# A change to a kernel

A Trainium2 kernel in raw Bass. Each change is traced through the code before it is run; then its result is given, and at the end why.

## The inputs

From the reference program:

~~~python
D_MODEL = 1024
BATCH = 1
SEQ = 512
DEPTH = 1
CHUNK = 64
EPS = 1e-6
GMLP_BLOCK = 128
GMLP_GROUPS = 4
GMLP_GROUP_DIM = 128
GMLP_WIDTH = GMLP_GROUPS * GMLP_GROUP_DIM
HG_HEADS = 8
HG_DK = 128
HG_DV = D_MODEL // HG_HEADS
HG_WIDTH = HG_HEADS * HG_DK
HG_VWIDTH = HG_HEADS * HG_DV
N_BRANCH = 2
D_FF = 4 * D_MODEL
IN_SPLITS = (GMLP_WIDTH, GMLP_WIDTH, HG_WIDTH, HG_WIDTH, HG_VWIDTH, HG_VWIDTH, D_MODEL, D_MODEL)
IN_COLS = sum(IN_SPLITS)
DEPTH_2 = 2
N_A = DEPTH_2 // 2
N_B = DEPTH_2 - N_A
N_HEADS = 16
HEAD_DIM = D_MODEL // N_HEADS
CONV_W = 3
D_FF_2 = 2816
Q_BLOCK = 128
_drawn_inputs = setup_inputs
def setup_inputs(seed=0):
    out = dict(first_inputs(seed))
    for name, value in second_inputs(seed + 1).items():
        if name != "x":
            out[name + "_2"] = value
    return out
def setup_inputs(seed=0):
    import zlib
    import numpy as np
    out = dict(_drawn_inputs(seed))
    spreads = {}
    factors = {'gmlp_ln_g': 3.265,
     'gmlp_ln_b': 8.0,
     'gmlp_bs': 2.757,
     'hg_norm_g': 2.942,
     'attn_norm_2': 3.383,
     'ffn_norm_2': 5.384,
     'kv_norm_2': 28.985,
     'k_norm_2': 31.997,
     'q_norm_2': 27.439}
    for name, (base, spread) in spreads.items():
        noise = np.random.default_rng([zlib.crc32(name.encode()), seed]).standard_normal(out[name].shape)
        drawn = base * np.exp(spread * noise) if base else spread * noise
        out[name] = __import__('jax').numpy.asarray(drawn.astype(out[name].dtype))
    for name, factor in factors.items():
        out[name] = (out[name] * factor).astype(out[name].dtype)
    return out
~~~

## The kernel

This version passes the check below. Parts that the changes do not touch are left out, as marked.

~~~python
from contextlib import ExitStack, contextmanager
import numpy as np
import concourse.bass as bass
from concourse import mybir
P = 128
SEQ = 512
D = 1024
DT = D // P
GROUPS = 4
HEADS_H = 8
D_FF1 = 4 * D
FF1_CHUNKS = D_FF1 // D
D_FF2 = 2816
FF2_TILES = D_FF2 // P
FF2_CHUNKS = (8, 8, 6)
HEADS_A = 16
HEAD_DIM = 64
EPS = 1e-6
BLK = SEQ // P
HALVES = (64, 32, 16, 8, 4, 2, 1)
LEVELS = len(HALVES)
NEG = -1e30
EXP_AND_LOG = 6
ARENA = 17328
RING = 3
FEED = 2
FILL = {0: [("zu", i) for i in range(4)], 8: [("gb", 6), ("gb", 7), ("upa", 0), ("upa", 1), ("upa", 2)]}
# ... lines 28 to 31 left out
ORDER = [("zv", i) for i in range(4)]
# ... lines 33 to 40 left out
AT = {key: i for i, key in enumerate(ORDER)}
START = {name: i for (name, n), i in AT.items() if n == 0}
N_PANELS = len(ORDER)
LEVEL_GROUPS = ((0, 1), (2, 3), (4, 5), (6,))
GROUPS_L = len(LEVEL_GROUPS)
CONST_COLS, LATE_COLS, PARAM_COLS = {}, {}, {}
# ... lines 47 to 51 left out
N_CONST = _at
LATE = _at = CONST_COLS["reset"][0]
# ... lines 54 to 56 left out
N_LATE = _at - LATE
# ... lines 58 to 64 left out
N_PARAM = _at
# ... lines 66 to 68 left out
HID_HEADS, HID_MIX, HID_FF1, HID_CONV, HID_FFN0, HID_ATTN, HID_FFN1 = 0, 8, 16, 48, 56, 78, 86
class Steps:
    def __init__(self, eng, sem):
        self.eng, self.sem, self.n = eng, sem, 0
    def done(self, ins):
        ins.then_inc(self.sem, 1)
        self.n += 1
        return ins
    def wait(self):
        self.eng.wait_ge(self.sem, self.n)
def build(nc, xT, panels, const, late, param, rows, ws, outT):
    F, R, BF = mybir.dt.float32, mybir.dt.float32r, mybir.dt.bfloat16
    ALU, AX = mybir.AluOpType, mybir.AxisListType
    ACT = mybir.ActivationFunctionType
    ctx = ExitStack()
    with ctx:
        def sb(name, shape, dt=F):
            return ctx.enter_context(nc.sbuf_tensor(name, shape, dt))
        def sem(name):
            return ctx.enter_context(nc.semaphore(name))
# ... lines 89 to 94 left out
        b_hi = sb("b_hi", [P, DT, SEQ], R)
        b_lo = sb("b_lo", [P, DT, SEQ], R)
        A, B = (a_hi, a_lo), (b_hi, b_lo)
# ... lines 98 to 104 left out
        def c(name):
            a, n = (CONST_COLS if name in CONST_COLS else LATE_COLS)[name]
            return consts[:, a:a + n]
        def gain(name, i=0):
            a, _ = PARAM_COLS[name]
            return params[:, a + i:a + i + 1]
        used = [0]
        def take(*shape):
            n = int(np.prod(shape))
            a = used[0]
            used[0] += n
            assert used[0] <= ARENA, used[0]
            v = arena[:, a:a + n]
            if len(shape) == 2:
                v = v.rearrange("p (a n) -> p a n", a=shape[0])
            return v
# ... lines 121 to 158 left out
        OFF_P = [0, 128, 384, 768]
        OFF_T = [0, 5 * P, 8 * P, 4 * P]
        q_raw, q_n, q_sq, o_all = take(SEQ), take(SEQ), take(SEQ), take(SEQ)
        q_inv = q_sq
        prob, prob_t = [take(1280) for _ in range(2)], take(2, 1280)
        row_neg, row_sum, row_inv = take(2 * BLK), take(2 * BLK), take(2 * BLK)
        logit, logit_a, log_c = (prob_t[:, 0, 0:SEQ], prob_t[:, 0, SEQ:2 * SEQ], prob_t[:, 1, 0:SEQ])
        gate, gate_l = squares, sum_sq
        forget = gm_hi[:, 0, :]
        ps = ctx.enter_context(nc.psum_tensor("ps", [P, 8, SEQ], F))
# ... lines 169 to 175 left out
        x_high, x_low = sem("x_high"), sem("x_low")
        hid_high, hid_low = sem("hid_high"), sem("hid_low")
        squared, summed = sem("squared"), sem("summed")
        sums_ready, sums_read, root_ready = sem("sums_ready"), sem("sums_read"), sem("root_ready")
# ... lines 180 to 193 left out
            "level_made", "level_taken", "kv_made", "states_done"))
        scores_clear = sem("scores_clear")
        spans_done, decays_done, queries_decayed = (sem(n) for n in ("spans_done", "decays_done", "queries_decayed"))
        o_made, o_squared, y_b, cum_done = sem("o_made"), sem("o_squared"), sem("y_b"), sem("cum_done")
        cum_keyed = sem("cum_keyed")
        relu_done, conv_done, silu_done, hid_raw = (sem(n) for n in (
            "relu_done", "conv_done", "silu_done", "hid_raw"))
        k_squared, k_normed, v_copied, v_spread = (sem(n) for n in (
            "k_squared", "k_normed", "v_copied", "v_spread"))
        l_abs, l_log, log_done, forget_high, forget_done = (sem(n) for n in (
            "l_abs", "l_log", "log_done", "forget_high", "forget_done"))
        scored, maxed, exped, scaled, turned_p, copied_even, copied_odd, attended, attn_read = (sem(n) for n in (
            "scored", "maxed", "exped", "scaled", "turned_p", "copied_even", "copied_odd", "attended", "attn_read"))
        q_squared, q_normed, gate_log, gate_arg, gate_done = (sem(n) for n in (
            "q_squared", "q_normed", "gate_log", "gate_arg", "gate_done"))
        def bank_of(p):
            return p if p < GROUPS else p % 2
        def even(buf):
            return buf.rearrange("p (j c n) -> p j c n", j=BLK // 2, c=2)[:, :, 0, :]
        def odd(buf):
            return buf.rearrange("p (j c n) -> p j c n", j=BLK // 2, c=2)[:, :, 1, :]
        def odd_back(buf):
            return buf.rearrange("p (j c n) -> p j c n", j=BLK // 2, c=2)[:, :, 1, ::-1]
        def halves_of(buf):
            return [buf[:, i * SEQ // 2:(i + 1) * SEQ // 2].rearrange("p (j n) -> p j n", j=BLK // 2) for i in (0, 1)]
        block = ctx.enter_context(nc.Block())
        S = START
        SCORES = {(0, 3): (2, 0), (0, 2): (3, 0), (0, 0): (3, 384), (0, 1): (4, 0),
                  (1, 3): (5, 0), (1, 2): (6, 0), (1, 0): (6, 384), (1, 1): (7, 0)}
        SCORE_ORDER = [(side, b) for b in (3, 2, 0, 1) for side in (0, 1)]
        SOFTMAX_ORDER = [(0, 3), (1, 3), (0, 2), (0, 0), (1, 2), (1, 0), (0, 1), (1, 1)]
        SCORES_BEFORE = (1, 2, 5, 5, 6, 6, 7, 8)
        MAXIMA_BEFORE = (1, 2, 4, 4, 6, 6, 7, 8)
        TURNED = [(2, [(0, 0, 0)]), (3, [(0, 3, 0), (0, 1, P)]), (5, [(1, 0, 0)]), (6, [(1, 3, 0), (1, 1, P)]),
                  (7, [(0, 2, 0), (1, 2, 2 * P)])]
        def half_of(side):
            return slice(side * HEAD_DIM, (side + 1) * HEAD_DIM)
        @block.sync
        def _(sp):
            def load(p):
                if p >= RING:
                    sp.wait_ge(w_low, p - RING + 1)
                sp.dma_start(w_raw[:, p % RING, :], panels[p]).then_inc(w_in[p % RING], 16)
            sp.dma_start(params[:], param).then_inc(param_in, 16)
            for m in range(DT):
                sp.dma_start(x[:, m, :], xT[m]).then_inc(x_in[m], 16)
                if m < 2:
                    load(m)
# ... lines 242 to 259 left out
        def _(pool):
            def low(p):
                if p >= N_PANELS:
                    return
                pool.wait_ge(w_high, p + 1)
                if p >= RING:
                    pool.wait_ge(made, p - RING + 1)
                nc.gpsimd.tensor_tensor(w_lo[:, p % RING, :], w_raw[:, p % RING, :], w_hi[:, p % RING, :].bitcast(F),
                                        ALU.subtract).then_inc(w_low, 1)
            for p in range(N_PANELS):
                low(p)
        @block.scalar
        def _(act):
            steps = Steps(act, act_steps)
            def high(p):
                if p >= N_PANELS:
                    return
                act.wait_ge(w_in[p % RING], 16 * (p // RING + 1))
                if p >= RING:
                    act.wait_ge(made, p - RING + 1)
                nc.scalar.copy(w_hi[:, p % RING, :], w_raw[:, p % RING, :]).then_inc(w_high, 1)
            def split(dst, src, scale=None):
                return nc.scalar.activation(dst, src, ACT.Copy, scale=1.0 if scale is None else scale)
            def load_exp_and_log():
                act.add_instruction(mybir.InstLoadActFuncSet(
                    name=nc.get_next_instruction_name(), act_func_set_id=EXP_AND_LOG, ins=[], outs=[]))
            def root(r, src, inv_n, dst):
                act.wait_ge(sums_ready, r + 1)
                nc.scalar.activation(dst, src, ACT.Ln, bias=c("eps"), scale=inv_n).then_inc(sums_read, 1)
                act.wait_ge(sums_read, r + 1)
                nc.scalar.activation(dst, dst, ACT.Exp, scale=-0.5).then_inc(root_ready, 1)
            def stream_root(r):
                load_exp_and_log()
                root(r, ps[:, 7, :], 1.0 / D, inv_rms[:, :])
            def log_sigmoid_part(dst, src, done):
                steps.done(nc.scalar.activation(dst, src, ACT.Abs))
                steps.wait()
                steps.done(nc.scalar.activation(dst, dst, ACT.Exp, scale=-1.0))
                steps.wait()
                nc.scalar.activation(dst, dst, ACT.Ln, bias=1.0).then_inc(done, 1)
            def square_x(s, m):
                if s > 0 or m >= 2:
                    act.wait_ge(summed, 8 * s + m - 1)
                nc.scalar.activation(squares[:, m % 2, :], x[:, m, :], ACT.Square).then_inc(squared, 1)
            def split_x(m, name, to):
                split(to[0][:, m, :], x[:, m, :], gain(name, m)).then_inc(x_high, 1)
# ... lines 306 to 316 left out
            def gelu(t, panel):
                act.wait_ge(evicted, AT[panel] + 1)
                nc.scalar.activation(t, t, ACT.Gelu).then_inc(gelu_done, 1)
# ... lines 320 to 326 left out
            def norm_gmlp():
                act.wait_ge(ln_var, BLK)
                steps.done(nc.scalar.activation(ln_root[:, :], ln_mv[:, :, 1], ACT.Ln, bias=c("eps")))
                steps.wait()
                nc.scalar.activation(ln_inv[:, :], ln_root[:, :], ACT.Exp, scale=-0.5).then_inc(ln_rooted, 1)
            def split_gmlp(groups):
                for gr in groups:
                    act.wait_ge(y_a, gr + 1)
                    split(gm_hi[:, gr, :], zu[:, gr, :]).then_inc(gm_high, 1)
            def head(h, a):
# ... lines 337 to 399 left out
                if a is not None:
                    act.wait_ge(y_b, a + 1)
                    split(b_hi[:, a, :], o_tmp[:, :]).then_inc(hid_high, 1)
                for e in range(1, len(fill)):
                    high(p + 6 + e)
# ... lines 405 to 414 left out
            for m in range(DT):
                act.wait_ge(y_mixed, m + 1)
                if m == 0:
                    act.wait_ge(made, AT["gb", 7] + 1)
                split(a_hi[:, m, :], y[:, m, :]).then_inc(hid_high, 1)
            def residual(p0, s, name, to):
                for m in range(DT):
                    high(p0 + m + FEED)
                    act.wait_ge(evicted, p0 + m + 1)
                    square_x(s, m)
                    split_x(m, name, to)
            residual(S["out1"], S_FFN, "norm_ffn", B)
            def ff1_up(ch):
                p0 = S["ff1"] + 16 * ch
                for m in range(DT):
                    high(p0 + m + FEED)
                    if ch == 0 and m == 0:
                        stream_root(R_FFN)
                    act.wait_ge(hid_raw, 8 * ch + (m + 1))
                    split(a_hi[:, m, :], relu_sq[:, m % 2, :]).then_inc(hid_high, 1)
            for ch in range(FF1_CHUNKS):
                ff1_up(ch)
# ... lines 437 to 459 left out
            for m in range(DT):
# ... lines 461 to 463 left out
                act.wait_ge(hid_raw, m + (8 * FF1_CHUNKS + 1))
                split(a_hi[:, m, :], conv_o[:, m % 2, :]).then_inc(hid_high, 1)
            residual(S["out2"], S_FFN0, "ffn_0", B)
            def ffn(l):
                base = S[f"ffn_{l}"]
                raw0 = 8 * FF1_CHUNKS + DT + l * FF2_TILES
                p0, t0 = base, 0
                for n, size in enumerate(FF2_CHUNKS):
                    for m in range(size):
                        p = p0 + 2 * m
                        high(p + FEED)
                        if n == 0 and m == 0:
                            stream_root(R_FFN1 if l else R_FFN0)
                        act.wait_ge(conv_done, m + (l * FF2_TILES + t0 + 1))
                        nc.scalar.activation(conv_u[:, m % 2, :], conv_u[:, m % 2, :],
                                             ACT.Silu).then_inc(silu_done, 1)
                        high(p + FEED + 1)
                        act.wait_ge(hid_raw, m + (raw0 + t0 + 1))
                        split((b_hi if l else a_hi)[:, m, :], conv_o[:, m % 2, :]).then_inc(hid_high, 1)
                    p0 += 2 * size
                    t0 += size
                    if n == len(FF2_CHUNKS) - 1 and l == 0:
                        residual(p0, S_ATTN1, "kv", B)
                    else:
                        for m in range(DT):
                            high(p0 + m + FEED)
                    p0 += DT
            ffn(0)
            def root_k(m):
                if m > 0:
                    act.wait_ge(k_normed, m)
                root(R_K + m, ps[:, 7, :], 1.0 / HEAD_DIM, k_inv[:, :])
            for m in range(DT):
                high(S["k"] + m + FEED)
                if m == 0:
                    stream_root(R_ATTN1)
# ... lines 500 to 503 left out
            for m in range(DT):
                high(S["v"] + m + FEED)
                if m == 0:
                    root_k(DT - 1)
# ... lines 508 to 511 left out
                split_x(m, "attn_1", A)
            high(S["f"] + FEED)
            act.wait_ge(l_abs, 1)
            steps.done(nc.scalar.activation(logit_a, logit_a, ACT.Exp, scale=-1.0))
            steps.wait()
            nc.scalar.activation(logit_a, logit_a, ACT.Ln, bias=1.0).then_inc(l_log, 1)
            def forget_rows():
                act.wait_ge(log_done, 1)
                split(forget, log_c).then_inc(forget_high, 1)
            def softmax(a):
                for (side, b), before in zip(SOFTMAX_ORDER, MAXIMA_BEFORE):
                    bk, at = SCORES[side, b]
                    act.wait_ge(maxed, a * 2 * BLK + before)
                    nc.scalar.activation(prob[side][:, OFF_P[b]:OFF_P[b] + P * (b + 1)], ps[:, bk, at:at + P * (b + 1)],
                                         ACT.Exp, bias=row_neg[:, side * BLK + b:side * BLK + b + 1],
                                         accum_out=row_sum[:, side * BLK + b:side * BLK + b + 1]).then_inc(exped, 1)
            def copy_prob(a):
                for side in range(2):
                    act.wait_ge(turned_p, a * len(TURNED) + 2 * side + 1)
                    nc.scalar.copy(prob_t[:, side, 0:SEQ], ps[:, 5 if side else 2, :]).then_inc(copied_even, 1)
                act.wait_ge(turned_p, a * len(TURNED) + 5)
                nc.scalar.copy(prob_t[:, :, OFF_T[2]:], ps[:, 7, :].rearrange("p (s n) -> p s n", s=2)).then_inc(copied_even, 1)
            def pair(m, a):
                p = S["qg"] + 2 * m if m is not None else None
                if m is not None:
                    high(p + FEED)
                if a is not None:
                    softmax(a)
                if m is not None:
                    act.wait_ge(evicted, p + 1)
                    nc.scalar.activation(q_sq[:, :], q_raw[:, :], ACT.Square).then_inc(q_squared, 1)
                    high(p + FEED + 1)
                    root(R_Q + m, ps[:, 4, :], 1.0 / HEAD_DIM, q_inv[:, :])
                if a is not None:
                    copy_prob(a)
                if m == 0:
                    forget_rows()
                if m is not None:
                    act.wait_ge(evicted, p + 2)
                    log_sigmoid_part(gate_l[:, :], gate[:, m % 2, :], gate_log)
                    act.wait_ge(gate_arg, m + 1)
                    nc.scalar.activation(gate[:, m % 2, :], gate_l[:, :], ACT.Exp).then_inc(gate_done, 1)
                if a is not None:
                    act.wait_ge(attn_read, a + 1)
                    split(b_hi[:, a, :], o_all[:, :]).then_inc(hid_high, 1)
            for m in range(DT):
                pair(m, m - 1 if m > 0 else None)
            high(S["out3"] + FEED)
            pair(None, DT - 1)
            for m in range(DT):
                if m > 0:
                    high(S["out3"] + m + FEED)
                act.wait_ge(evicted, S["out3"] + m + 1)
                square_x(S_FFN1, m)
                split_x(m, "ffn_1", A)
            ffn(1)
        @block.vector
        def _(dve):
            v = nc.vector
            steps = Steps(dve, dve_steps)
            def link(ins):
                steps.done(ins)
                steps.wait()
            def bank(p):
                return ps[:, bank_of(p), :]
            def wait_made(p):
                dve.wait_ge(made, p + 1)
            def scale_out(dst, p):
                wait_made(p)
                return v.tensor_tensor(dst, bank(p), inv_rms[:, :], ALU.mult)
            def wait_root(r):
                dve.wait_ge(root_ready, r + 1)
# ... lines 584 to 597 left out
            def low_x(n, m, name, to):
                dve.wait_ge(x_high, 8 * n + m + 1)
                v.scalar_tensor_tensor(to[1][:, m, :], x[:, m, :], gain(name, m), to[0][:, m, :].bitcast(F),
                                       ALU.mult, ALU.subtract).then_inc(x_low, 1)
            def low_hid(count, m, src, to):
                dve.wait_ge(hid_high, count)
                v.tensor_tensor(to[1][:, m, :], src, to[0][:, m, :].bitcast(F),
                                ALU.subtract).then_inc(hid_low, 1)
            def residual(p0, s, n, name, to):
                for m in range(DT):
                    wait_made(p0 + m)
                    if s == S_FFN:
                        dve.wait_ge(x_again[m], 16)
                    v.tensor_tensor(x[:, m, :], x[:, m, :], bank(p0 + m), ALU.add).then_inc(evicted, 1)
                    if s is not None:
                        sum_squares(s, m)
                    low_x(n, m, name, to)
# ... lines 615 to 626 left out
            def layer_norm(b):
                v.tensor_scalar(vn[:, b, :], ps[:, 2 + b, :], ln_mv[:, b, 0:1], ln_inv[:, b:b + 1],
                                ALU.subtract, ALU.mult).then_inc(v_normed, 1)
            def gmlp_bias():
                dve.wait_ge(ws_summed, 1)
                for gr in range(GROUPS):
                    at = slice(gr * P, (gr + 1) * P)
                    steps.done(v.scalar_tensor_tensor(mix_bias[:, at], ps[:, 7, at], gain("ln_b", gr), rows_sb[:, at],
                                                      ALU.mult, ALU.add))
                steps.wait()
            def gmlp_stats():
                for b in range(BLK):
                    dve.wait_ge(v_turned, b + 1)
                    link(v.bn_stats(ln_stats[:, b, :], ps[:, 2 + b, :]))
                    v.bn_aggr(ln_mv[:, b, :], ln_stats[:, b, :]).then_inc(ln_var, 1)
            def gmlp_out(gr):
                dve.wait_ge(mixed, gr + 1)
                bias = mix_bias[:, gr * P:(gr + 1) * P].unsqueeze(1).broadcast_to([P, BLK, P])
                v.scalar_tensor_tensor(zv[:, gr, :].rearrange("p (b n) -> p b n", b=BLK),
                                       ps[:, 2 + gr, :].rearrange("p (b n) -> p b n", b=BLK),
                                       gain("ln_g", gr), bias, ALU.mult, ALU.add).then_inc(mixed_read, 1)
            def gmlp_gate(gr):
                dve.wait_ge(mixed_read, gr + 1)
                dve.wait_ge(gelu_done, GROUPS + gr + 1)
                v.tensor_tensor(zu[:, gr, :], zu[:, gr, :], zv[:, gr, :], ALU.mult).then_inc(y_a, 1)
            def low_gmlp(gr):
                dve.wait_ge(gm_high, gr + 1)
                v.tensor_tensor(gm_lo[:, gr, :], zu[:, gr, :], gm_hi[:, gr, :].bitcast(F),
                                ALU.subtract).then_inc(gm_low, 1)
# ... lines 656 to 681 left out
            def states(a):
                dve.wait_ge(kv_made, a + 1)
                link(v.tensor_copy(state[:, 0, :], ps[:, 3, 0:P]))
                for n in range(1, BLK - 1):
                    ins = v.scalar_tensor_tensor(state[:, n, :], state[:, n - 1, :], chunk_decay[:, n:n + 1],
                                                 ps[:, 3, n * P:(n + 1) * P], ALU.mult, ALU.add)
                    if n < BLK - 2:
                        link(ins)
                ins.then_inc(states_done, 1)
            cum_k = g
            def key_order(buf, first, across, half, column=1):
                steps = [[across, 2], [2 * half, SEQ // (4 * half)], [column, half]]
                return bass.AP(buf.tensor, buf.offset + first, [buf.ap[0]] + steps)
            def turn_back():
                for i, part in enumerate((even, odd_back)):
                    v.tensor_copy(halves_of(cum_r)[i], part(cum))
                    ins = v.tensor_tensor(halves_of(cum_k)[i], part(cum), part(za), ALU.subtract)
                ins.then_inc(cum_keyed, 1)
# ... lines 700 to 712 left out
            def decay_queries(tiles):
                for n in tiles:
                    half = HALVES[n - 1]
                    lv = qk[:, 1 + n, SEQ // 2:SEQ].rearrange("p (s h) -> p s h", h=half)
                    qv = q[:, :].rearrange("p (b s h) -> p b s h", s=2, h=half)[:, :, 1, :]
                    v.tensor_tensor(lv, lv, qv, ALU.mult).then_inc(queries_decayed, 1)
            def fill_out(p):
                name, m = ORDER[p]
                if name == "upa":
                    wait_made(p)
                    dve.wait_ge(gate_a, m + 1)
                    v.tensor_tensor(y[:, m, :], y[:, m, :], bank(p), ALU.mult).then_inc(evicted, 1)
                else:
                    scale_out({"zu": zu, "ga": y, "gb": gb}[name][:, m, :], p).then_inc(evicted, 1)
# ... lines 727 to 846 left out
            def ff1_up(ch):
                p0 = S["ff1"] + 16 * ch
                for m in range(DT):
                    if ch == 0 and m == 0:
                        wait_root(R_FFN)
                    scale_out(relu[:, m % 2, :], p0 + m).then_inc(evicted, 1)
                    dve.wait_ge(evicted, p0 + (m + 1))
                    v.scalar_tensor_tensor(relu_sq[:, m % 2, :], relu[:, m % 2, :], 0.0, relu[:, m % 2, :],
                                           ALU.max, ALU.mult).then_inc(hid_raw, 1)
                    low_hid(8 * ch + (HID_FF1 + m + 1), m, relu_sq[:, m % 2, :], A)
# ... lines 857 to 886 left out
            def convolve(dst, src, taps):
                link(v.tensor_scalar(dst, src[:, 2:SEQ + 2], taps[2], None, ALU.mult))
                link(v.scalar_tensor_tensor(dst, src[:, 1:SEQ + 1], taps[1], dst, ALU.mult, ALU.add))
                return v.scalar_tensor_tensor(dst, src[:, 0:SEQ], taps[0], dst, ALU.mult, ALU.add)
# ... lines 891 to 901 left out
            def ffn(l):
                p0, t0 = S[f"ffn_{l}"], 0
                hid0 = HID_FFN1 if l else HID_FFN0
                v.memset(padded[:, :, 0:2], 0.0)
                wait_root(R_FFN1 if l else R_FFN0)
                for n, size in enumerate(FF2_CHUNKS):
                    for m in range(size):
                        p, j = p0 + 2 * m, m % 2
                        scale_out(padded[:, j, 2:SEQ + 2], p).then_inc(evicted, 1)
                        dve.wait_ge(evicted, p + 1)
                        convolve(conv_u[:, j, :], padded[:, j, :],
                                 [gain(f"conv_{l}", m + (t * FF2_TILES + t0)) for t in range(3)]).then_inc(conv_done, 1)
                        scale_out(conv_t[:, j, :], p + 1).then_inc(evicted, 1)
                        dve.wait_ge(evicted, p + 2)
                        dve.wait_ge(silu_done, m + (l * FF2_TILES + t0 + 1))
                        v.tensor_tensor(conv_o[:, j, :], conv_u[:, j, :], conv_t[:, j, :],
                                        ALU.mult).then_inc(hid_raw, 1)
                        low_hid(m + (hid0 + t0 + 1), m, conv_o[:, j, :], B if l else A)
                    p0 += 2 * size
                    t0 += size
                    last = n == len(FF2_CHUNKS) - 1
                    if last and l == 0:
                        residual(p0, S_ATTN1, X_KV, "kv", B)
                    else:
                        for m in range(DT):
                            wait_made(p0 + m)
                            v.tensor_tensor(x[:, m, :], x[:, m, :], bank(p0 + m), ALU.add).then_inc(evicted, 1)
                    p0 += DT
            ffn(0)
            wait_root(R_ATTN1)
            def norm_k(m):
                wait_root(R_K + m)
                v.scalar_tensor_tensor(k_all[:, m, :], k_raw[:, m % 2, :], gain("k_norm"), k_inv[:, :],
                                       ALU.mult, ALU.mult).then_inc(k_normed, 1)
# ... lines 936 to 953 left out
            dve.wait_ge(evicted, p + 1)
            link(v.tensor_scalar(logit, logit, gain("b_f"), None, ALU.add))
            v.scalar_tensor_tensor(logit_a, logit, -1.0, logit, ALU.mult, ALU.max).then_inc(l_abs, 1)
            v.tensor_scalar(q_gain[:, :], gain("q_norm"), HEAD_DIM ** -0.5, None, ALU.mult)
# ... lines 958 to 960 left out
            dve.wait_ge(l_log, 1)
            link(v.scalar_tensor_tensor(logit, logit, 0.0, logit_a, ALU.min, ALU.subtract))
            v.tensor_tensor_scan(log_c, c("ones")[:, 0:1].broadcast_to([P, SEQ]), logit, 0.0,
                                 ALU.mult, ALU.add).then_inc(log_done, 1)
            def forget_rows():
                dve.wait_ge(forget_high, 1)
                dve.wait_ge(log_done, 1)
                for r in (slice(32, 64), slice(96, 128)):
                    ins = v.tensor_tensor(forget[r, :], log_c[r, :], forget[r, :].bitcast(F), ALU.subtract)
                ins.then_inc(forget_done, 1)
            def maxima(a):
                for (side, b), before in zip(SOFTMAX_ORDER, SCORES_BEFORE):
                    bk, at = SCORES[side, b]
                    dve.wait_ge(scored, a * 2 * BLK + before)
                    v.tensor_reduce(row_neg[:, side * BLK + b:side * BLK + b + 1], ps[:, bk, at:at + P * (b + 1)],
                                    AX.X, ALU.max, negate=True).then_inc(maxed, 1)
            def scale_prob(a):
                dve.wait_ge(exped, a * 2 * BLK + 2 * BLK)
                link(v.reciprocal(row_inv[:, :], row_sum[:, :]))
                for side in range(2):
                    for b in range(BLK):
                        at = prob[side][:, OFF_P[b]:OFF_P[b] + P * (b + 1)]
                        v.tensor_scalar(at, at, row_inv[:, side * BLK + b:side * BLK + b + 1], None,
                                        ALU.mult).then_inc(scaled, 1)
            def copy_prob(a):
                for side in range(2):
                    dve.wait_ge(turned_p, a * len(TURNED) + 2 * side + 2)
                    v.tensor_copy(prob_t[:, side, SEQ:2 * SEQ], ps[:, 6 if side else 3, :]).then_inc(copied_odd, 1)
            def pair(m, a):
                p = S["qg"] + 2 * m if m is not None else None
                if a is not None:
                    maxima(a)
                    scale_prob(a)
                if m is not None:
                    scale_out(q_raw[:, :], p).then_inc(evicted, 1)
                if a is not None:
                    copy_prob(a)
                if m is not None:
                    wait_root(R_Q + m)
                    v.scalar_tensor_tensor(q_n[:, :], q_raw[:, :], q_gain[:, :], q_inv[:, :],
                                           ALU.mult, ALU.mult).then_inc(q_normed, 1)
                    if m == 0:
                        forget_rows()
                    scale_out(gate[:, m % 2, :], p + 1).then_inc(evicted, 1)
                if a is not None:
                    dve.wait_ge(gate_done, a + 1)
                    dve.wait_ge(attended, a + 1)
                    if a > 0:
                        dve.wait_ge(hid_high, HID_ATTN + a)
                    v.tensor_tensor(o_all[:, :], ps[:, 4, :], gate[:, a % 2, :], ALU.mult).then_inc(attn_read, 1)
                if m is not None:
                    dve.wait_ge(gate_log, m + 1)
                    v.scalar_tensor_tensor(gate_l[:, :], gate[:, m % 2, :], 0.0, gate_l[:, :], ALU.min,
                                           ALU.subtract).then_inc(gate_arg, 1)
                if a is not None:
                    low_hid(a + (HID_ATTN + 1), a, o_all[:, :], B)
            for m in range(DT):
                pair(m, m - 1 if m > 0 else None)
            pair(None, DT - 1)
            residual(S["out3"], S_FFN1, X_FFN1, "ffn_1", A)
            ffn(1)
        @block.tensor
        def _(pe):
            def product(p, hi, lo, tiles=DT, ready=None, done=None, part=None):
                j = p % RING
                part = part or (0, tiles)
                if part[0] == 0:
                    pe.wait_ge(w_low, p + 1)
                    if p >= GROUPS:
                        pe.wait_ge(evicted, p - 1)
                for kt in range(*part):
                    if ready is not None:
                        pe.wait_ge(ready, done + (kt + 1))
                    wh, wl = w_hi[:, j, kt * P:(kt + 1) * P], w_lo[:, j, kt * P:(kt + 1) * P]
                    o = ps[:, bank_of(p), :]
                    nc.tensor.matmul(o, wh, hi[:, kt, :], start=(kt == 0), stop=False)
                    nc.tensor.matmul(o, wh, lo[:, kt, :], start=False, stop=False)
                    ins = nc.tensor.matmul(o, wl, hi[:, kt, :], start=False, stop=(kt == tiles - 1))
                if part[1] == tiles:
                    ins.then_inc(made, 1)
            def sums(bank_n, weights, src):
                nc.tensor.matmul(ps[:, bank_n, :], weights, src, start=True, stop=True).then_inc(sums_ready, 1)
            def stream_sums(s):
                if s == S_MIX:
                    pe.wait_ge(c_in, 16)
                pe.wait_ge(summed, 8 * s + 8)
                sums(7, c("ones"), sum_sq[:, :])
            def linear(p0, n, hi, lo, ready, done, tiles=DT, stream=None):
                for m in range(n):
                    product(p0 + m, hi, lo, tiles, ready if m == 0 else None, done)
                    if m == 0 and stream is not None:
                        stream_sums(stream)
            def first_pair():
                def part(p, kt, w, src, start=False, stop=False):
                    return nc.tensor.matmul(ps[:, p, :], w[:, p, kt * P:(kt + 1) * P], src[:, kt, :],
                                            start=start, stop=stop)
                for kt in range(DT + 2):
                    if kt < DT:
                        pe.wait_ge(x_high, kt + 1)
                        for p in range(2):
                            pe.wait_ge(w_high, p + 1)
                            part(p, kt, w_hi, a_hi, start=(kt == 0))
                    if kt >= 2:
                        pe.wait_ge(x_low, kt - 1)
                        for p in range(2):
                            part(p, kt - 2, w_hi, a_lo)
                for p in range(2):
                    pe.wait_ge(w_low, p + 1)
                    for kt in range(DT):
                        ins = part(p, kt, w_lo, a_hi, stop=(kt == DT - 1))
                    ins.then_inc(made, 1)
            pe.wait_ge(scores_clear, 1)
            for n in range(5):
                nc.tensor.matmul(ps[:, 7, :], scores[:, 0, :], scores[:, :, :], start=True, stop=True)
            first_pair()
            product(2, a_hi, a_lo)
            stream_sums(S_MIX)
            product(3, a_hi, a_lo)
            def turn_zv(b):
                pe.wait_ge(gelu_done, GROUPS)
                for gr in range(GROUPS):
                    ins = nc.tensor.transpose(ps[:, 2 + b, gr * P:(gr + 1) * P],
                                              zv[:, gr, b * P:(b + 1) * P], c("ident"))
                ins.then_inc(v_turned, 1)
            def mix():
                pe.wait_ge(v_normed, BLK)
                for gr in range(GROUPS):
                    for b in range(BLK):
                        ins = nc.tensor.matmul(ps[:, 2 + gr, b * P:(b + 1) * P], vn[:, b, gr * P:(gr + 1) * P],
                                               ws_sb[:, gr, :], start=True, stop=True)
                    ins.then_inc(mixed, 1)
            def turns(a):
# ... lines 1093 to 1095 left out
                else:
                    pe.wait_ge(mixed_read, GROUPS)
                for b in range(BLK):
                    ins = nc.tensor.transpose(ps[:, 2, b * P:(b + 1) * P], vT[:, b * P:(b + 1) * P], c("ident"))
# ... lines 1100 to 1128 left out
            def chunk_kv(a):
                pe.wait_ge(copied_v, a + 1)
                pe.wait_ge(copied_k, a + 1)
                for b in range(BLK - 1):
                    ins = nc.tensor.matmul(ps[:, 3, b * P:(b + 1) * P], k_nat[:, b, :], v_nat[:, b, :],
                                           start=True, stop=True)
                ins.then_inc(kv_made, 1)
            def outputs(a):
                if a > 0:
                    pe.wait_ge(y_b, a)
                pe.wait_ge(states_done, a + 1)
                pe.wait_ge(queries_decayed, a * (LEVELS + 1) + (LEVELS + 1))
                pe.wait_ge(level_taken, a * GROUPS_L + GROUPS_L)
                for b in range(BLK):
                    at = slice(b * P, (b + 1) * P)
                    ins = nc.tensor.matmul(ps[:, 7, at], v_nat[:, b, :], scores[:, b, :], start=True, stop=(b == 0))
                    if b > 0:
                        ins = nc.tensor.matmul(ps[:, 7, at], state[:, b - 1, :], qk[:, 1, at], start=False, stop=True)
                ins.then_inc(o_made, 1)
            def output_sums(a):
                pe.wait_ge(o_squared, a + 1)
                sums(2, c("ones"), o_sq[:, :])
            def up_a(m):
                product(S["upa"] + m, gm_hi, gm_lo, GROUPS, gm_low if m == 0 else None, 0)
# ... lines 1153 to 1220 left out
            def ffn(l):
                p0, t0 = S[f"ffn_{l}"], 0
                norm, hid = (A, B) if l else (B, A)
                for n, size in enumerate(FF2_CHUNKS):
                    linear(p0, 2 * size, *norm, x_low if n == 0 else None, 8 * (X_FFN1 if l else X_FFN0),
                           stream=(S_FFN1 if l else S_FFN0) if n == 0 else None)
                    p0 += 2 * size
                    linear(p0, DT, *hid, hid_low, (HID_FFN1 if l else HID_FFN0) + t0, tiles=size)
                    p0 += DT
                    t0 += size
            ffn(0)
            pe.wait_ge(late_in, 16)
            def k_sums(m):
                pe.wait_ge(k_squared, m + 1)
                pe.wait_ge(sums_read, R_K + m)
                sums(7, c("halves"), k_sq[:, m % 2, :])
            def spread_v(m):
                pe.wait_ge(evicted, S["v"] + m + 1)
                if m >= 2:
                    pe.wait_ge(v_copied, m - 1)
                for b in range(BLK):
                    ins = nc.tensor.transpose(ps[:, 2 + m % 2, b * P:(b + 1) * P],
                                              v_raw[:, m % 2, b * P:(b + 1) * P], c("ident"))
                ins.then_inc(v_spread, 1)
# ... lines 1245 to 1261 left out
            def score_heads(a):
                pe.wait_ge(q_normed, a + 1)
                for b in (3, 2, 0, 1):
                    if a > 0 and b == 1:
                        pe.wait_ge(attn_read, a)
                    for side in range(2):
                        bk, at = SCORES[side, b]
                        nc.tensor.matmul(ps[:, bk, at:at + P * (b + 1)], q_n[half_of(side), b * P:(b + 1) * P],
                                         k_all[half_of(side), a, 0:P * (b + 1)], start=True, stop=False)
                    for side in range(2):
                        bk, at = SCORES[side, b]
                        hot = (2 * a + side) * P
                        nc.tensor.matmul(ps[:, bk, at:at + P * (b + 1)],
                                         gm_lo[half_of(side), hot // SEQ, hot % SEQ:hot % SEQ + P],
                                         forget[half_of(side), 0:P * (b + 1)], start=False, stop=False)
                    for n in range(2):
                        part = slice((1 - n) * HEAD_DIM, (1 - n) * HEAD_DIM + P)
                        for side in range(2):
                            bk, at = SCORES[side, b]
                            ins = nc.tensor.matmul(ps[:, bk, at + b * P:at + (b + 1) * P], mask_q[half_of(side), part],
                                                   mask_k[half_of(side), part], start=False, stop=(n == 1))
                            if n == 1:
                                ins.then_inc(scored, 1)
            def turn_prob(a):
                pe.wait_ge(scaled, a * 2 * BLK + 2 * BLK)
                for bk, parts in TURNED:
                    for side, b, at in parts:
                        for qb in range(b, BLK):
                            off, to = OFF_P[qb] + b * P, at + (qb - b) * P
                            ins = nc.tensor.transpose(ps[:, bk, to:to + P], prob[side][:, off:off + P], c("ident"))
                    ins.then_inc(turned_p, 1)
            def attend(a):
                pe.wait_ge(copied_even, a * 3 + 3)
                pe.wait_ge(copied_odd, a * 2 + 2)
                for b in range(BLK):
                    for side in range(2):
                        f = b * P + side * HEAD_DIM
                        ins = nc.tensor.matmul(ps[half_of(side), 4, b * P:SEQ], v_all[:, a, f:f + HEAD_DIM],
                                               prob_t[:, side, OFF_T[b]:OFF_T[b] + SEQ - P * b],
                                               start=(b == 0), stop=(b == BLK - 1))
                ins.then_inc(attended, 1)
            def pair(m, a):
                p = S["qg"] + 2 * m if m is not None else None
                if a is not None:
                    score_heads(a)
                if m is not None:
                    product(p, a_hi, a_lo, DT, x_low if m == 0 else None, 8 * X_Q)
                    product(p + 1, a_hi, a_lo, part=(0, 4))
                    if a is not None:
                        pe.wait_ge(exped, a * 2 * BLK + 2 * BLK)
                    pe.wait_ge(q_squared, m + 1)
                    sums(4, c("halves"), q_sq[:, :])
                else:
                    product(S["out3"], b_hi, b_lo, DT, hid_low, HID_ATTN, part=(0, 7))
                    product(S["out3"] + 1, b_hi, b_lo, part=(0, 3))
                if a is not None:
                    turn_prob(a)
                if m is not None:
                    product(p + 1, a_hi, a_lo, part=(4, DT))
                else:
                    product(S["out3"] + 1, b_hi, b_lo, part=(3, 7))
                if a is not None:
                    if m is not None:
                        pe.wait_ge(sums_read, m + (R_Q + 1))
                    attend(a)
            pair(0, None)
            pe.wait_ge(forget_done, 1)
            for m in range(1, DT):
                pair(m, m - 1)
            pair(None, DT - 1)
            product(S["out3"], b_hi, b_lo, DT, hid_low, HID_ATTN, part=(7, DT))
            product(S["out3"] + 1, b_hi, b_lo, part=(7, DT))
            linear(S["out3"] + 2, DT - 2, b_hi, b_lo, None, None)
            ffn(1)
def constants():
    t = np.arange(P)
    levels = np.zeros((P, LEVELS, 2, P // 2), np.uint8)
    for n, half in enumerate(HALVES):
        later = t[t % (2 * half) >= half]
        same = t[:, None] // (2 * half) == later[None, :] // (2 * half)
        levels[:, n, 0] = same & (t[:, None] % (2 * half) < half)
        levels[:, n, 1] = levels[::-1, n, 0]
    diagonal = np.stack([np.eye(P), np.eye(P)[::-1]], axis=1).astype(np.uint8)
    reset = np.tile((np.arange(SEQ) % P != 0).astype(np.float32), (P, 1))
    def packed(a):
        return np.ascontiguousarray(a.reshape(P, -1)).view(np.float32)
    def bf16(a):
        return packed((np.ascontiguousarray(a, np.float32).view(np.uint32) >> 16).astype(np.uint16))
    band = np.arange(3 * HEAD_DIM)[None, :] - HEAD_DIM - t[:, None] % HEAD_DIM
    parts = {"ident": np.eye(P), "ones": np.ones((P, P)), "eps": np.full((P, 1), EPS), "reset": reset,
             "levels": packed(levels), "diagonal": packed(diagonal)}
    late = {"halves": (t[:, None] // HEAD_DIM == t[None, :] // HEAD_DIM),
            "mask_q": bf16(band == 0), "mask_k": bf16(np.where(band > 0, NEG, 0.0)),
            "onehot": -np.tile(np.eye(P // 4)[:, :HEADS_A], (4, 1))}
    return [np.concatenate([np.asarray(of[n], np.float32) for n in names], axis=1)
            for of, names in ((parts, CONST_COLS), (late, LATE_COLS))]
def by_panel(w):
    rows, cols = w.shape
    out = np.zeros((cols // P, P, DT, P), w.dtype)
    out[:, :, :rows // P] = w.reshape(rows // P, P, cols // P, P).transpose(2, 1, 0, 3)
    return out.reshape(cols // P, P, D)
def lay_out(i):
    w_in = i["w_in"][0]
    g = GROUPS * P
    zu, zv, zq, zf, zi, zo, ga, gb = (by_panel(w) for w in np.split(w_in, np.cumsum(
        [g, g, D, D, D, D, D]).tolist(), axis=1))
# ... lines 1368 to 1374 left out
    def ffn(l):
        a, gg = (by_panel(w) for w in np.split(i["ffn_w_up_2"][l], 2, axis=1))
        out, t = [], 0
        for size in FF2_CHUNKS:
            out.append(np.stack([a[t:t + size], gg[t:t + size]], axis=1).reshape(-1, P, D))
            out.append(by_panel(i["ffn_w_down_2"][l][t * P:(t + size) * P]))
            t += size
        return np.concatenate(out)
# ... lines 1383 to 1396 left out
    def cols(a):
        return a.reshape(-1, P).T
    parts = {"norm_mix": cols(i["norm_mix"][0]), "norm_ffn": cols(i["norm_ffn"][0]),
# ... lines 1400 to 1402 left out
             "hg_norm": i["hg_norm_g"][0][:, None], "k_norm": np.tile(i["k_norm_2"], 2)[:, None],
             "q_norm": np.tile(i["q_norm_2"][0], 2)[:, None], "b_f": b_f,
# ... lines 1405 to 1413 left out
def kernel(**inputs):
# ... lines 1415 to 1418 left out
    for name, a in lay_out({n: np.asarray(a) for n, a in inputs.items()}).items():
        a = np.ascontiguousarray(a)
        arrays[f"in_{name}"] = a
        args.append(nc.dram_tensor(f"in_{name}", a.shape, mybir.dt.from_np(a.dtype), kind="ExternalInput").ap())
    out = nc.dram_tensor("outT", (DT, P, SEQ), mybir.dt.float32, kind="ExternalOutput").ap()
# ... lines 1424 to 1427 left out
~~~

## The check

Each version is built for the chip and then run in the instruction-level simulator with its race detector on. The run must end, and the outputs must be finite and agree with the reference within bounds. A version can fail by a data race, a semaphore race, a deadlock, NaN or inf, wrong values, a read of memory that it has not written, or a refusal by the build. The simulator fills memory that was never written with NaN and refuses most reads of bytes that still belong to an earlier tile.

## Change 1, to the kernel above

~~~diff
--- before.py
+++ after.py
@@ -206,7 +206,10 @@
             "scored", "maxed", "exped", "scaled", "turned_p", "copied_even", "copied_odd", "attended", "attn_read"))
         q_squared, q_normed, gate_log, gate_arg, gate_done = (sem(n) for n in (
             "q_squared", "q_normed", "gate_log", "gate_arg", "gate_done"))
+        S = START
         def bank_of(p):
+            if p == S["out3"] + 2:
+                return 6
             return p if p < GROUPS else p % 2
         def even(buf):
             return buf.rearrange("p (j c n) -> p j c n", j=BLK // 2, c=2)[:, :, 0, :]
@@ -217,13 +220,12 @@
         def halves_of(buf):
             return [buf[:, i * SEQ // 2:(i + 1) * SEQ // 2].rearrange("p (j n) -> p j n", j=BLK // 2) for i in (0, 1)]
         block = ctx.enter_context(nc.Block())
-        S = START
         SCORES = {(0, 3): (2, 0), (0, 2): (3, 0), (0, 0): (3, 384), (0, 1): (4, 0),
                   (1, 3): (5, 0), (1, 2): (6, 0), (1, 0): (6, 384), (1, 1): (7, 0)}
         SCORE_ORDER = [(side, b) for b in (3, 2, 0, 1) for side in (0, 1)]
-        SOFTMAX_ORDER = [(0, 3), (1, 3), (0, 2), (0, 0), (1, 2), (1, 0), (0, 1), (1, 1)]
-        SCORES_BEFORE = (1, 2, 5, 5, 6, 6, 7, 8)
-        MAXIMA_BEFORE = (1, 2, 4, 4, 6, 6, 7, 8)
+        SOFTMAX_ORDER = [(side, b) for side in (0, 1) for b in (3, 2, 0, 1)]
+        SCORES_BEFORE = (1, 5, 5, 7, 7, 7, 7, 8)
+        MAXIMA_BEFORE = (1, 3, 3, 4, 5, 7, 7, 8)
         TURNED = [(2, [(0, 0, 0)]), (3, [(0, 3, 0), (0, 1, P)]), (5, [(1, 0, 0)]), (6, [(1, 3, 0), (1, 1, P)]),
                   (7, [(0, 2, 0), (1, 2, 2 * P)])]
         def half_of(side):
@@ -533,11 +535,10 @@
                 nc.scalar.copy(prob_t[:, :, OFF_T[2]:], ps[:, 7, :].rearrange("p (s n) -> p s n", s=2)).then_inc(copied_even, 1)
             def pair(m, a):
                 p = S["qg"] + 2 * m if m is not None else None
+                if a is not None:
+                    softmax(a)
                 if m is not None:
                     high(p + FEED)
-                if a is not None:
-                    softmax(a)
-                if m is not None:
                     act.wait_ge(evicted, p + 1)
                     nc.scalar.activation(q_sq[:, :], q_raw[:, :], ACT.Square).then_inc(q_squared, 1)
                     high(p + FEED + 1)
@@ -974,14 +975,14 @@
                     dve.wait_ge(scored, a * 2 * BLK + before)
                     v.tensor_reduce(row_neg[:, side * BLK + b:side * BLK + b + 1], ps[:, bk, at:at + P * (b + 1)],
                                     AX.X, ALU.max, negate=True).then_inc(maxed, 1)
-            def scale_prob(a):
-                dve.wait_ge(exped, a * 2 * BLK + 2 * BLK)
-                link(v.reciprocal(row_inv[:, :], row_sum[:, :]))
-                for side in range(2):
-                    for b in range(BLK):
-                        at = prob[side][:, OFF_P[b]:OFF_P[b] + P * (b + 1)]
-                        v.tensor_scalar(at, at, row_inv[:, side * BLK + b:side * BLK + b + 1], None,
-                                        ALU.mult).then_inc(scaled, 1)
+            def scale_prob(a, side):
+                dve.wait_ge(exped, a * 2 * BLK + (side + 1) * BLK)
+                of = slice(side * BLK, (side + 1) * BLK)
+                link(v.reciprocal(row_inv[:, of], row_sum[:, of]))
+                for b in range(BLK):
+                    at = prob[side][:, OFF_P[b]:OFF_P[b] + P * (b + 1)]
+                    v.tensor_scalar(at, at, row_inv[:, side * BLK + b:side * BLK + b + 1], None,
+                                    ALU.mult).then_inc(scaled, 1)
             def copy_prob(a):
                 for side in range(2):
                     dve.wait_ge(turned_p, a * len(TURNED) + 2 * side + 2)
@@ -990,10 +991,13 @@
                 p = S["qg"] + 2 * m if m is not None else None
                 if a is not None:
                     maxima(a)
-                    scale_prob(a)
+                    if a > 0:
+                        low_hid(a + HID_ATTN, a - 1, o_all[:, :], B)
+                    scale_prob(a, 0)
                 if m is not None:
                     scale_out(q_raw[:, :], p).then_inc(evicted, 1)
                 if a is not None:
+                    scale_prob(a, 1)
                     copy_prob(a)
                 if m is not None:
                     wait_root(R_Q + m)
@@ -1005,14 +1009,12 @@
                 if a is not None:
                     dve.wait_ge(gate_done, a + 1)
                     dve.wait_ge(attended, a + 1)
-                    if a > 0:
-                        dve.wait_ge(hid_high, HID_ATTN + a)
                     v.tensor_tensor(o_all[:, :], ps[:, 4, :], gate[:, a % 2, :], ALU.mult).then_inc(attn_read, 1)
                 if m is not None:
                     dve.wait_ge(gate_log, m + 1)
                     v.scalar_tensor_tensor(gate_l[:, :], gate[:, m % 2, :], 0.0, gate_l[:, :], ALU.min,
                                            ALU.subtract).then_inc(gate_arg, 1)
-                if a is not None:
+                if m is None:
                     low_hid(a + (HID_ATTN + 1), a, o_all[:, :], B)
             for m in range(DT):
                 pair(m, m - 1 if m > 0 else None)
@@ -1026,7 +1028,7 @@
                 part = part or (0, tiles)
                 if part[0] == 0:
                     pe.wait_ge(w_low, p + 1)
-                    if p >= GROUPS:
+                    if p >= GROUPS and p != S["out3"] + 2:
                         pe.wait_ge(evicted, p - 1)
                 for kt in range(*part):
                     if ready is not None:
@@ -1313,17 +1315,21 @@
                     sums(4, c("halves"), q_sq[:, :])
                 else:
                     product(S["out3"], b_hi, b_lo, DT, hid_low, HID_ATTN, part=(0, 7))
-                    product(S["out3"] + 1, b_hi, b_lo, part=(0, 3))
+                    product(S["out3"] + 1, b_hi, b_lo, part=(0, 6))
                 if a is not None:
                     turn_prob(a)
                 if m is not None:
                     product(p + 1, a_hi, a_lo, part=(4, DT))
                 else:
-                    product(S["out3"] + 1, b_hi, b_lo, part=(3, 7))
+                    product(S["out3"] + 1, b_hi, b_lo, part=(6, 7))
+                    pe.wait_ge(copied_odd, a * 2 + 2)
+                    product(S["out3"] + 2, b_hi, b_lo, part=(0, 3))
                 if a is not None:
                     if m is not None:
                         pe.wait_ge(sums_read, m + (R_Q + 1))
                     attend(a)
+                if m is None:
+                    product(S["out3"] + 2, b_hi, b_lo, part=(3, 7))
             pair(0, None)
             pe.wait_ge(forget_done, 1)
             for m in range(1, DT):
@@ -1331,7 +1337,8 @@
             pair(None, DT - 1)
             product(S["out3"], b_hi, b_lo, DT, hid_low, HID_ATTN, part=(7, DT))
             product(S["out3"] + 1, b_hi, b_lo, part=(7, DT))
-            linear(S["out3"] + 2, DT - 2, b_hi, b_lo, None, None)
+            product(S["out3"] + 2, b_hi, b_lo, part=(7, DT))
+            linear(S["out3"] + 3, DT - 3, b_hi, b_lo, None, None)
             ffn(1)
 def constants():
     t = np.arange(P)
~~~

### Trace

**Step 1. The hunks in order.**
- `S = START` moves above `bank_of`. `bank_of` sends panel out3+2 to PSUM bank 6.
- `SOFTMAX_ORDER`, `SCORES_BEFORE` and `MAXIMA_BEFORE` change. They govern waits on `scored` and `maxed`, over banks 2 to 7.
- ACT `pair`: `softmax(a)` now precedes `high(p + FEED)`.
- DVE `scale_prob` splits by side and uses halves of `row_inv` and `row_sum`.
- DVE `pair`: `low_hid` for a-1 moves after `maxima(a)`. `scale_out(q_raw)` sits between the two scalings. The `hid_high` wait before the `o_all` write goes, and the trailing `low_hid` runs only when m is None.
- PE `product`: out3+2 skips its `evicted` wait.
- PE `pair(None, 7)`: out3+1 splits (0,6),(6,7). A `copied_odd` wait is added, then out3+2 parts (0,3) and (3,7) around `attend`.
- PE tail: out3+2 part (7,8), then `linear` over five panels.

**Step 2. Does each maximum read finished scores?** PE loops `for b in (3, 2, 0, 1)` with sides inside and increments `scored` at n == 1. The counts are (0,3)=1, (1,3)=2, (0,2)=3, (1,2)=4, (0,0)=5, (1,0)=6, (0,1)=7, (1,1)=8. The DVE order is now (0,3),(0,2),(0,0),(0,1),(1,3),(1,2),(1,0),(1,1), with waits 1,5,5,7,7,7,7,8.
- Bank 2 needs 1. Bank 3 needs both 3 and 5, and waits 5. Bank 4 needs 7.
- Bank 5 needs 2, and bank 6 needs 4 and 6; both wait 7. Bank 7 needs 8.

At count 7 PE may still write (1,1), which is only bank 7. No bank is shared with a write in flight. For a=3 the base is 24 and the same offsets hold.

**Step 3. Can ACT's Exp collide with a DVE maximum?** The Trainium skill's PSUM page makes two engines in one bank and quadrant an error, two reads included. In the new order `maxed` ends bank 2 at 1, bank 3 at 3, bank 4 at 4, bank 5 at 5, bank 6 at 7 and bank 7 at 8. `MAXIMA_BEFORE` is (1,3,3,4,5,7,7,8), which matches bank by bank. Each Exp also has its own `row_neg` column by then.

**Step 4. Split scaling.** `dve.wait_ge(exped, a * 2 * BLK + (side + 1) * BLK)`: for a=0 it waits 4, and the first four Exps are all side 0. Side 1 waits 8. For a=7 the waits are 60 and 64. While side 0 is scaled, ACT writes `prob[1]` and `row_sum[:, 4:8]`, disjoint from `prob[0]` and `row_sum[:, 0:4]`. The reciprocal goes through `link`, so its result is complete before the scalars are read; the vector page's stale-scalar warning is met.

Are the buffers free for the next pair? `maxima(a+1)` rewrites `row_neg` after DVE saw all 8 Exps of a. `softmax(a+1)` rewrites `row_sum` behind a `maxed` that follows the linked reciprocal. It rewrites `prob` after ACT saw `turned_p` at 5a+5. PE still waits `scaled` at 8a+8, and eight increments still occur.

**Step 5. Can the moved `softmax` starve PE?** In pair m, PE needs panels p and p+1. The previous ACT pair converted them, because its `high(p' + 2)` and `high(p' + 3)` are p and p+1. `high(p+2)` waits `made` p, which the previous pair supplies. PE runs `score_heads(a)`, `product(p)` and `product(p+1)` part (0,4), then waits `exped` and `q_squared`. DVE needs `exped` 8a+4 before `scale_out(q_raw)`, and ACT supplies it without needing `evicted`. ACT then squares. DVE's side 1 needs only Exps. `turn_prob` gets `scaled`, and the copies follow. No edge points back.

**Step 6. The delayed `low_hid`.** DVE in pair (m,a) calls `low_hid(a + HID_ATTN, a - 1, ...)`. The old call for a-1 had count (a-1)+79 = 78+a, the same value. Calls: a=1 handles tile 0 with 79; a=4 handles tile 3 with 82; a=7 handles tile 6 with 85, then the m None call handles tile 7 with 86. That makes eight `hid_low` increments in order, none doubled.

Can `o_all` be overwritten while ACT's split still reads it? The removed wait was `hid_high` ≥ 78+a, and the moved `low_hid` waits exactly that earlier in the same DVE stream. DVE's own read of `o_all` also precedes the write, with many instructions and waits between. The read of `o_all` after its write passes through `attn_read`, ACT's split and `hid_high`, so it is ordered by semaphores.

Does waiting there deadlock? The split for a-1 ends ACT's previous pair, before `softmax(a)`, and needs only `attn_read` a, already issued by DVE.

**Step 7. Last pair on PE.** `product(out3, part=(0,7))` waits `hid_low` 79 to 85. Number 85 comes after DVE `maxima(7)`, whose scores PE issued first. That closes. Out3+1 part (0,6) and (6,7) reads k tiles 0 to 6, already waited for by out3. The intermediate transposes use banks 2, 3, 5, 6 and 7, not its bank 0 or 1.

**Step 8. Is bank 6 free for out3+2?** Its last users are `turn_prob(7)`'s transposes and DVE's `copied_odd` copy, `ps[:, 6 if side else 3, :]`. The added wait is 7*2+2 = 16, the second copy of that pair, so the bank 6 read is complete. Exps and maxima precede `scaled`. The first matmul has `start=True` and covers the bank; later parts use start False, and no other start enters bank 6. `attend` uses bank 4, so its flags do not disturb the open group.

Could waiting 16 hang? DVE's copies need `turned_p` 37 and 39, all already issued by PE. DVE's preceding work needs nothing from out3+2.

**Step 9. Weights for out3+2.** `product` still waits `w_low` out3+3. ACT issues `high(S["out3"] + FEED)` before `pair(None, ...)`, waiting `made` ≥ out3, met by the last gate panel. GpSimd needs the same count and `w_high`. The three unfinished panels occupy three different slots of RING=3, so none is overwritten. The load of out3+3 waits on lowering out3, but its conversion to `w_hi` waits `made` out3+1.

**Step 10. Completion order and eviction.** Parts (7,8) run out3, out3+1, out3+2, so `made` rises in panel order. Tile 7 is guarded by `hid_low` 86 in the first. DVE `residual` reads `bank(p0 + m)`, which for m=2 gives bank 6. Out3+3 waits `evicted` out3+2, meaning out3+1, the owner of its parity bank, is read. Out3+4 waits out3+3, stronger than it needs. `DT - 3` = 5 panels cover out3+3 to out3+7. ACT's `high(out3+3)` follows `evicted` out3+1, reachable since out3 needs no panel from out3+3 on. Stream sums use bank 7, apart from bank 6.

**Step 11. Omitted lines.** `sum_squares` is left out, and nothing in the diff alters its inputs. `S` is defined before any call of `bank_of`. The new `row_inv` slices are ordinary SBUF fp32 operands.

**Step 12. Weighing.** No fault was found. The riskiest new access is out3+2 accumulating in bank 6 without the `evicted` wait; `pe.wait_ge(copied_odd, a * 2 + 2)` closes it. Next is the `o_all` overwrite without its own wait, closed by the moved `low_hid`. The arithmetic is unchanged. The forecast is a pass.

Verdict before the run: it passes the check (chance of passing: 93 in 100).

### Result

The version passed the check. It also gave the right result on a Trainium2 chip.

## Why change 1 passed

A near version deadlocked:

~~~text
DeadlockException: Deadlock detected!
simulate(): machine quiescent with 30 timeline(s) still parked — deadlock:
  core 0 I-15606: parked on SemWait { wait: SyncWait { sync_type: semaphore, id: 106, ant_name: Some("evicted"), wait_mode: sem_ge_imm, wait_value: Some(278), wait_reg: None }, receive_overhead_ns: 29 }
  core 0 I-1641: parked on SemWait { wait: SyncWait { sync_type: semaphore, id: 103, ant_name: Some("w_high"), wait_mode: sem_ge_imm, wait_value: Some(281), wait_reg: None }, receive_overhead_ns: 8 }
[cut]
~~~

From that version to this one:

~~~diff
--- before.py
+++ after.py
@@ -1029,5 +1029,5 @@
                 if part[0] == 0:
                     pe.wait_ge(w_low, p + 1)
-                    if p >= GROUPS:
+                    if p >= GROUPS and p != S["out3"] + 2:
                         pe.wait_ge(evicted, p - 1)
                 for kt in range(*part):
~~~

The weak point is PE opening `out3`+2 before it has finished `out3`. The code shows the cycle that the exemption prevents. `product` normally waits `pe.wait_ge(evicted, p - 1)`; for `out3`+2 that is `evicted` at `out3`+1, meaning `out3` has been read out. DVE reads `out3` only after `made` rises, and that comes from `part=(7, DT)`, issued on PE later. That part also needs the last `hid_low`, which needs `attend(7)`, also later on PE. PE would wait for its own later work.

The near version has that wait. Its message shows a wait for `evicted` at 278 and one for `w_high` at 281. The message names no engine; likely 278 is PE's wait, giving `out3` = 277. Then 281 is likely GpSimd's wait for `out3`+3, whose `high` ACT issues only after `evicted` reaches `out3`+1.

Dropping the wait is safe because `bank_of` puts `out3`+2 in bank 6, so parity-bank eviction does not concern it. Bank 6's last reader is DVE's second `copy_prob` copy, and `pe.wait_ge(copied_odd, a * 2 + 2)`, here 16, covers it. The PSUM page of the Trainium skill makes two engines in one bank and quadrant at once an error, so that wait is needed. A version without it was not run.

The trace in hindsight. The forecast was right. Step 8 decided it: bank 6 is free once `copied_odd` reaches 16, and that wait is reachable. Step 7 adds that parts (0,7) need only `hid_low` up to 85, and step 12 named the riskiest access. The trace justified the missing `evicted` wait by bank safety but did not state that keeping it would deadlock; the near run supplies that. The pass settles the doubt about hangs in steps 5, 6 and 8 for this build. Step 11 rested on the left-out `sum_squares`. The chip run gave the right result, which the simulator pass alone would not have shown.

To carry over. When a matmul group is opened early on PE, check whether its generic bank-free wait depends on a group that the same PE stream finishes later. If that wait is dropped, find the wait that covers the last reader of the bank actually used.
